# A change to a kernel

A Trainium2 kernel in Tile for eight cores. Each change is traced through the code before it is run; then its result is given, and at the end why.

## The inputs

From the reference program:

~~~python
D_MODEL = 1024
BATCH = 1
SEQ = 256
DEPTH = 2
N_BRANCH = 4
BRANCH_WIDTH = 256
SGU_HEADS = 4
SGU_HEAD_DIM = BRANCH_WIDTH // SGU_HEADS
SGU_CHUNK = 128
CONV_WIDTH = 3
POOL_WINDOWS = (2, 4, 8, 16)
POOL_GROUPS = len(POOL_WINDOWS)
POOL_GROUP_DIM = BRANCH_WIDTH // POOL_GROUPS
GLA_HEADS = 4
GLA_DK = 32
GLA_DV = BRANCH_WIDTH // GLA_HEADS
GLA_RANK = 16
GLA_TAU = 16.0
GLA_CHUNK = 64
D_FF = 2816
N_EXPERTS = 8
TOP_K = 2
EPS = 1e-6
A_COLS = 2 * BRANCH_WIDTH
B_COLS = 3 * BRANCH_WIDTH
C_COLS = BRANCH_WIDTH
D_COLS = 2 * GLA_HEADS * GLA_DK + 2 * GLA_HEADS * GLA_DV + GLA_RANK
G_COLS = N_BRANCH * D_MODEL
IN_COLS = A_COLS + B_COLS + C_COLS + D_COLS + G_COLS
SPLITS = (A_COLS, A_COLS + B_COLS, A_COLS + B_COLS + C_COLS, A_COLS + B_COLS + C_COLS + D_COLS)
N_DENSE = (DEPTH + 1) // 2
N_MOE = DEPTH // 2
kernel_name = "hybrid_gated_multimixer_moe_trunk"
~~~

The reference program's inputs, by name, type and shape, before any split over the cores:

~~~text
x: bfloat16 [1, 256, 1024]
norm_mix: bfloat16 [2, 1024]
w_in: bfloat16 [2, 1024, 6416]
b_gate: bfloat16 [2, 4, 1024]
sgu_w: bfloat16 [2, 4, 128, 128]
sgu_b: bfloat16 [2, 4, 128]
sgu_norm: bfloat16 [2, 256]
conv_w: bfloat16 [2, 3, 256]
conv_b: bfloat16 [2, 256]
pool_w: bfloat16 [2, 4, 64, 64]
pool_scale: bfloat16 [2, 256]
gla_wg2: bfloat16 [2, 16, 128]
gla_bg: bfloat16 [2, 128]
gla_norm: bfloat16 [2, 64]
branch_proj: bfloat16 [2, 4, 256, 1024]
w_out: bfloat16 [2, 1024, 1024]
norm_ffn: bfloat16 [2, 1024]
ffn_w1: bfloat16 [1, 1024, 2816]
ffn_w3: bfloat16 [1, 1024, 2816]
ffn_w2: bfloat16 [1, 2816, 1024]
moe_router: bfloat16 [1, 1024, 8]
moe_w1: bfloat16 [1, 8, 1024, 2816]
moe_w3: bfloat16 [1, 8, 1024, 2816]
moe_w2: bfloat16 [1, 8, 2816, 1024]
final_norm: bfloat16 [1024]
~~~

## The kernel

This version passes the check below. Parts that the changes do not touch are left out, as marked.

~~~python
import ml_dtypes
import numpy as np
import concourse.bass as bass
from concourse import mybir
BF = mybir.dt.bfloat16
HF = mybir.dt.float16
F32 = mybir.dt.float32
ACT = mybir.ActivationFunctionType
OP = mybir.AluOpType
AX = mybir.AxisListType
GROUPS = [list(range(8))]
EPS = 1e-6
SH = ("core_a", "core_b", "hbm")
S, D, F = 256, 1024, 2816
FL = F // 8
CAP = 128
A0, B0, C0, D0, G0 = 0, 512, 1280, 1536, 2320
ET = mybir.EngineType
I32 = mybir.dt.int32
def input_shard_spec():
    return {
        "norm_ffn": (None, SH),
# ... lines 23 to 40 left out
    ident = (p == f).astype(np.float32)
    ones = np.ones((128, 128), np.float32)
    upper = (p <= f).astype(np.float32)
    iota = np.broadcast_to(np.arange(256)[None, :], (128, 256))
# ... lines 45 to 56 left out
def kernel(tc, ins, outs):
    nc = tc.nc
    with tc.manual_schedule(engines={ET.SP, ET.PE, ET.Activation, ET.DVE, ET.Pool}):
        _kernel(tc, nc, ins, outs[0])
def _kernel(tc, nc, ins, out):
# ... lines 62 to 64 left out
    sp, act, pe, dve, pool_e = nc.sync, nc.scalar, nc.tensor, nc.vector, nc.gpsimd
    def dep(a, b, sync=False):
        cls = mybir.DependencyClass.Sync if sync else mybir.DependencyClass.NoSync
        tc.add_manual_dep(a.ins, b.ins.name, mybir.DependencyInfo(cls, mybir.DependencyReason.DATA), reason="order")
    def flip(q):
        return q + 1 - (q % 2) * 2
    import contextlib
    with contextlib.ExitStack() as st:
        cpool = st.enter_context(tc.sbuf_pool(name="cpool", bufs=1))
        wpool = st.enter_context(tc.sbuf_pool(name="wpool", bufs=1))
        apool = st.enter_context(tc.sbuf_pool(name="apool", bufs=1))
        tpool = st.enter_context(tc.sbuf_pool(name="tpool", bufs=1))
        tf = st.enter_context(tc.sbuf_pool(name="tf", bufs=12))
        tb = st.enter_context(tc.sbuf_pool(name="tb", bufs=7))
        psum = st.enter_context(tc.psum_pool(name="psum", bufs=8))
        def ps(name, dtype=F32):
            return psum.tile([128, 512 if dtype == F32 else 1024], dtype, name=name, tag="ps")
        def tft(name):
            return tf.tile([128, S], F32, name=name, tag="tf")
        stream = []
        LEAD = 1.8
        def wdma(out_, in_, us, gate=True):
            d = sp.dma_start(out=out_, in_=in_)
            if gate:
                t, j = 0.0, len(stream) - 1
                while j >= 0 and t < LEAD:
                    t += stream[j][1]
                    j -= 1
                if j >= 0:
                    dep(d, stream[j][0], sync=True)
            stream.append((d, us))
            return d
        def load_branch_w(l):
            w = ins["w_in"][l].rearrange("(k p) n -> p k n", p=128)
            wb = wpool.tile([128, 8, 448], BF, name=f"wb{l}", tag="wb")
            pool_e.memset(wb[:, :, 144:160], 0.0)
            def ld(a, z, src, n=None):
                wdma(wb[:, :, a:z], w[:, :, src if n is None else bass.ds(src, n)], 0.73 if z - a > 32 else 0.45, l > 0)
# ... lines 103 to 117 left out
        def load_gate_w(l):
            w = ins["w_in"][l].rearrange("(k p) n -> p k n", p=128)
            wg = wpool.tile([128, 4, 8, 128], BF, name=f"wg{l}", tag="wg")
            for i in range(4):
                for j in range(2):
                    load_small(1)
                    wdma(
                        wg[:, i, 4 * j : 4 * j + 4], w[:, 4 * j : 4 * j + 4, bass.ds(pid_s * 128 + (G0 + i * D), 128)], 0.73
                    )
            return wg
        def load_proj_w(l):
            wp = wpool.tile([128, 8, 128], BF, name=f"wp{l}", tag="wp")
            for i in range(4):
                wdma(wp[32 * i : 32 * i + 32], ins["branch_proj"][l, i].rearrange("(r c) n -> c r n", c=32), 0.36)
            return wp
        def load_out_w(l):
            t = wpool.tile([128, 8, 128], BF, name=f"wo{l}", tag="wo")
            v_ = ins["w_out"][l].rearrange("(k p) n -> p k n", p=128)
            return t, [(t[:, 4 * j : 4 * j + 4], v_[:, 4 * j : 4 * j + 4], 0.73) for j in range(2)]
        x_tok = apool.tile([128, 2, D], BF, name="x_tok", tag="big1")
        const = cpool.tile([128, const_np.shape[1]], HF, name="const")
# ... lines 139 to 143 left out
        ident = const[:, 0:128]
        ones = const[:, 128:256]
        upper = const[:, 256:384]
        onup = const[:, 128:384].rearrange("p (a t) -> p a t", a=2)
        iota = const[:, 384:640]
        rep4 = const[:, 640:768]
        mh = cpool.tile([128, 2], F32, name="mh")
        dve.memset(mh[:], -0.5)
        warm = cpool.tile([128, 1], F32, name="warm")
        dve.memset(warm[:], 0.0)
        zer = cpool.tile([128, S], F32, name="zer")
        dve.memset(zer[:], 0.0)
        rown = cpool.tile([8, 128], BF, name="rown")
        act.dma_start(out=rown[:], in_=ins["norm_mix"][0].rearrange("(k p) -> k p", p=128))
        rowa = cpool.tile([10, 128], BF, name="rowa")
        rowb = cpool.tile([12, 128], BF, name="rowb")
        rowc = cpool.tile([5, 128], BF, name="rowc")
        wb, wg, wp, wo = [None, None], [None, None], [None, None], [None, None]
        wg2 = cpool.tile([16, 2, 32], BF, name="wg2")
        band = cpool.tile([128, 2, 256], HF, name="band")
        sgw = cpool.tile([128, 2, 128], BF, name="sgw")
        sgb = cpool.tile([1, 2, 128], BF, name="sgb")
        sgn = cpool.tile([128, 2, 32], BF, name="sgn")
        pw = cpool.tile([64, 2, 32], BF, name="pw")
        rt = cpool.tile([128, 8], BF, name="rt")
        oh8 = cpool.tile([128, 8], HF, name="oh8")
        x_own = apool.tile([128, 2, 128], BF, name="x_own")
        wg2r = cpool.tile([16, 2, 4, 32], BF, name="wg2r")
        cx = cpool.tile([128, S + 2], HF, name="cx")
        cs = cpool.tile([128, 2], F32, name="cs")
        halfc = cpool.tile([128, 2, 32], BF, name="halfc")
        ident32 = cpool.tile([128, 128], F32, name="ident32")
        ones32 = cpool.tile([128, 128], F32, name="ones32")
# ... lines 177 to 211 left out
        def load_small(n):
            with nc.allow_non_contiguous_dma(reason="small parameter loads"):
                for _ in range(min(n, len(small))):
                    o_, i_ = small.pop(0)
                    sp.dma_start(out=o_, in_=i_)
# ... lines 217 to 220 left out
        zdum = zer[:].bitcast(HF)
        def keep_warm(n):
            p = ps("pdum")
            for _ in range(n):
                pe.matmul(p[:, 0:512], zdum[:, 0:128], zdum[:, 0:512], start=True, stop=True)
        act.activation(warm[:], warm[:], ACT.Softplus)
        keep_warm(8)
        identb = cpool.tile([128, 128], BF, name="identb")
# ... lines 229 to 231 left out
        g0f = cpool.tile([128, 8], F32, name="g0f")
        dve.tensor_copy(g0f[:], pta[:, 0:8])
        ss0 = cpool.tile([128, 2], F32, name="ss0")
        junk = apool.tile([128, D], BF, name="junk", tag="junk")
        act.activation(junk[:], x_tok[:, 0], ACT.Square, accum_out=ss0[:, 0:1])
        act.activation(junk[:], x_tok[:, 1], ACT.Square, accum_out=ss0[:, 1:2])
        hT = apool.tile([128, 8, S], HF, name="hT0", tag="xa")
# ... lines 239 to 249 left out
        def make_r(name, ss):
            r = tpool.tile([128, 6], F32, name=f"r_{name}", tag="r4")
            dve.tensor_scalar(r[:, 0:2], ss, 1.0 / D, EPS, OP.mult, OP.add)
            pool_e.tensor_tensor(r[:, 0:2], r[:, 0:2], mh[:], OP.pow)
            dve.tensor_scalar(r[:, 4:6], ss, EPS / D, EPS * EPS, OP.mult, OP.add)
            dg = None
            if name != "f0":
                dg = tft(f"dg_{name}")
                dve.tensor_scalar(dg[:, 0:128], ident32[:], r[:, 0:1], None, OP.mult)
                act.activation(dg[:, 128:256], ident32[:], ACT.Copy, scale=r[:, 1:2])
            dve.tensor_tensor(r[:, 2:4], r[:, 0:2], r[:, 0:2], OP.mult)
            return r, dg
        def make_prb(name, dg):
            p = ps(f"prb_{name}")
            pe.matmul(p[:, 0:S], ones32[:], dg[:], start=True, stop=True)
            return p
        def make_rb(name, p):
            rb = tpool.tile([128, S], F32, name=f"rb_{name}", tag="rb")
            act.copy(rb[:], p[:, 0:S])
            return rb
        class Group:
            def __init__(self, *outs):
                self.outs = outs
                self.block = tc.collective(replica_groups=GROUPS, shared_outs=[o[:] for o in outs], sems=len(outs))
                self.cc = self.block.__enter__()
            def send(self, i, src, pat):
                if pat.startswith("all"):
                    return self.cc.remote_dma_broadcast_einops(
                        self.outs[i][:].rearrange("p r f -> p (r f)"),
                        src[:].rearrange("p r f -> p (r f)"),
                        remote_sem=self.cc.sems[i],
                        rearrange="R p (S f) -> S p (R f)",
                    )
                return self.cc.remote_dma_broadcast_einops(self.outs[i][:], src, remote_sem=self.cc.sems[i], repeat=pat)
            def wait(self, i, inc):
                self.cc.wait_inc(self.cc.sems[i], inc, acquire=[self.outs[i][:]])
                return self.outs[i]
            def allgather(self, i, src):
                return self.wait(i, self.send(i, src, "R p f -> S p R f"))
            def alltoall(self, i, src):
                return self.wait(i, self.send(i, src, "all"))
            def close(self):
                self.block.__exit__(None, None, None)
        def dest(name, tag, f=S, dtype=HF):
            return apool.tile([128, 8, f], dtype, name=name, tag=tag)
        def dest_s(name, w_=1):
            return apool.tile([128, 8, 2, w_], F32, name=f"ssa_{name}", tag=f"ssa{w_}")
        spin = cpool.tile([128, 1], F32, name="spin")
        def norm_exchange(name, gcol, grp, base, route=False, sums_first=False, warmers=8):
            xg = tb.tile([128, S], HF, name=f"xg_{name}", tag="tb")
            dve.tensor_scalar(xg[:], xres[:], pf[:, gcol : gcol + 1], None, OP.mult)
            sq = tb.tile([128, S], BF, name=f"sq_{name}", tag="tb")
# ... lines 302 to 305 left out
            if route:
# ... lines 307 to 311 left out
                xg = tpool.tile([128, 2, 128], HF, name="xtk")
# ... lines 313 to 316 left out
            ss1 = tpool.tile([128, 2, w_], F32, name=f"ss1_{name}", tag="ss1")
            sums = dve.tensor_copy(ss1[:], p1v)
            pat = "R p n f -> S p n R f" if route else "R p f -> S p R f"
            def send_x():
                return grp.send(base, xg[:], pat)
            def send_s():
                return grp.send(base + 1, ss1[:], "R p n f -> S p R n f")
            if route or sums_first:
                i1 = send_s()
                i0 = send_x()
                ssa = grp.wait(base + 1, i1)
                pool_e.memset(spin[:], 0.0)
                xa = grp.wait(base, i0)
            else:
                i0 = send_x()
                i1 = send_s()
                xa = grp.wait(base, i0)
                pool_e.memset(spin[:], 0.0)
                ssa = grp.wait(base + 1, i1)
            grp.close()
            ss = tpool.tile([128, 2, w_], F32, name=f"ss_{name}", tag="ss")
# ... lines 338 to 341 left out
        scT = cpool.tile([128, 2, S], HF, name="scT")
        sgwT, cdiag = [None, None], [None, None]
        C_G2, C_GG = 2.0 * 0.7978845608028654 * 0.044715, 1.0 / 0.044715
        def prep_bias():
            ptb = ps("ptb", BF)
            pe.transpose(ptb[:, 0:10], rowa[:], identb[0:10, 0:10])
            hbs = cpool.tile([128, 10], F32, name="hbs")
            dve.tensor_scalar(hbs[:, 0:2], ptb[:, 0:2], -1.0, None, OP.mult)
            dve.tensor_scalar(hbs[:, 2:10], ptb[:, 2:10], 0.5, None, OP.mult)
            return hbs
        pf = cpool.tile([128, 17], F32, name="pf")
        def prep_branch():
# ... lines 354 to 358 left out
            cd = cpool.tile([128, 6, 32], BF, name="cdiag")
# ... lines 360 to 365 left out
            t = cpool.tile([128, 2, 128], BF, name="sgwT")
# ... lines 367 to 375 left out
        def prep_gains():
            ptb = ps("ptd", BF)
            pe.transpose(ptb[:, 0:5], rowc[:], identb[0:5, 0:5])
            dve.tensor_copy(pf[:, 12:17], ptb[:, 0:5])
        hbs = xres = None
        def mixer(l, hT, r, dg, grp):
            nonlocal hbs, xres
            b, g = wb[l], wg[l]
            def tgroup(name, lhs, m):
                p = ps(name)
                for k in range(8):
                    pe.matmul(p[0:m, 0:S], lhs(k), hT[:, k], start=(k == 0), stop=(k == 7))
                return p
            y = apool.tile([128, S], HF, name=f"y{l}", tag="y")
            sg = apool.tile([128, 4, S], HF, name=f"sg{l}", tag="sg")
# ... lines 391 to 397 left out
            kq = tb.tile([128, S], HF, name=f"kq{l}", tag="tb")
# ... lines 399 to 403 left out
            glr = tpool.tile([16, S], HF, name=f"glr{l}", tag="glr")
# ... lines 405 to 415 left out
            def pv_mm(n):
                for k in range(8):
                    pe.matmul(
                        pvv[:, n], hT[:, k, n * 128 : n * 128 + 128], b[:, k, 256:448], start=(k == 0), stop=(k == 7)
                    )
# ... lines 421 to 437 left out
            vz = tpool.tile([128, 2, 128], HF, name=f"vz{l}", tag="vz")
# ... lines 439 to 441 left out
            vq = tpool.tile([128, 2, 64], F32, name=f"vq{l}", tag="vq")
# ... lines 443 to 447 left out
            gv = tpool.tile([128, 2, 64], HF, name=f"gv{l}", tag="gv")
# ... lines 449 to 459 left out
            v2 = tpool.tile([128, 2, 64], F32, name=f"v2{l}", tag="v2")
            dve.scalar_tensor_tensor(v2[:], vq[:], 1.0, v, OP.add, OP.mult)
            nv = tpool.tile([128, 2], F32, name=f"nv{l}", tag="nv")
            nrm = tpool.tile([128, 2], F32, name=f"nrm{l}", tag="nrm")
            jk = tpool.tile([128, 64], F32, name=f"jk{l}", tag="jk")
            uq = tft(f"uq{l}")
            def gate_mm(i):
                return tgroup(f"pgate{l}_{i}", lambda k: g[:, i, k], 128)
            def gate_part(i, p, ks):
                for k in ks:
                    pe.matmul(p[:, 0:S], g[:, i, k], hT[:, k], start=(k == 0), stop=(k == 7))
            def gate_ev(i, p):
                gs = tft(f"gs{l}_{i}")
                dve.tensor_tensor(gs[:], p[:, 0:S], rb[:], OP.mult)
                c = 2 + 4 * l + i
                act.activation(sg[:, i], gs[:], ACT.Tanh, scale=0.5, bias=hbs[:, c : c + 1])
            pg0 = gate_mm(0)
            pcs = []
            for n in range(4):
                pc = ps(f"pc{l}_{n}")
                pcs.append(pc)
                for s_ in range(n // 2 + 1):
                    m_ = 64 if n % 2 == 0 and s_ == n // 2 else 128
                    pe.matmul(
# ... lines 484 to 486 left out
                        start=True,
                        stop=True,
                        tile_position=(32 * n, 0),
                    )
            dve.tensor_tensor(scT[0:64, 0, 0:64], pcs[0][0:64, 0:64], upper[0:64, 0:64], OP.mult)
            dve.tensor_tensor(scT[:, 0, 64:128], pcs[1][:, 0:64], upper[:, 64:128], OP.mult)
            act.copy(scT[:, 0, 128:192], pcs[2][:, 0:64])
            for n in range(2):
# ... lines 495 to 498 left out
            )
            dve.tensor_tensor(scT[0:64, 1, 128:192], pcs[2][0:64, 64:128], upper[0:64, 0:64], OP.mult)
            dve.tensor_scalar(nv[:], nv[:], 1.0 / 256, EPS, OP.mult, OP.add)
            pool_e.tensor_tensor(nv[:], nv[:], mh[:], OP.pow)
            th = tft(f"th{l}")
            act.activation(th[:], p1s[:], ACT.Tanh, scale=0.5)
            pg1 = ps(f"pgate{l}_1")
            gate_part(1, pg1, range(4))
            pm = ps(f"pm{l}")
            for n in range(2):
                pe.matmul(pm[0:32, n * 128 : n * 128 + 128], ones[0:1, 0:32], sgb[:, l], start=(n == 0), stop=False)
            po = ps(f"po{l}")
            pe.matmul(po[:, 0:64], scT[:, 0, 0:128], gv[:, 0], start=True, stop=True)
            pe.matmul(po[:, 64:128], scT[:, 0, 128:256], gv[:, 0], start=True, stop=False)
            pe.matmul(po[:, 64:128], scT[:, 1, 128:256], gv[:, 1], start=False, stop=True)
            for n in range(2):
                act.activation(jk[:], po[:, n * 64 : n * 64 + 64], ACT.Square, accum_out=nrm[:, n : n + 1])
            dve.scalar_tensor_tensor(uq[0:32], uq[0:32], C_GG, p1s[0:32], OP.add, OP.mult)
            dve.scalar_tensor_tensor(nrm[:], nrm[:], 1.0 / 64, r[:, 4:6], OP.mult, OP.add)
            pool_e.tensor_tensor(nrm[:], nrm[:], mh[:], OP.pow)
            act.activation(th[0:32], uq[0:32], ACT.Tanh, scale=C_G2 / 2)
            pcv = ps(f"pcv{l}")
            for i in range(3):
# ... lines 522 to 528 left out
            pl = tpool.tile([64, S], HF, name=f"pl{l}", tag="pl")
            act.copy(pl[:], pp[0:64, 0:S])
            vn = tpool.tile([128, 2, 32], HF, name=f"vn{l}", tag="vn")
            for n in range(2):
                dve.scalar_tensor_tensor(vn[:, n], v2[:, n, 0:32], nv[:, n : n + 1], sgn[:, l], OP.mult, OP.mult)
            dve.scalar_tensor_tensor(y[32:64], pcv[32:64, 0:S], pf[32:64, l : l + 1], p1s[64:96], OP.add, OP.mult)
            for n in range(2):
                pe.matmul(pm[0:32, n * 128 : n * 128 + 128], vn[:, n], sgwT[l], start=False, stop=(n == 1))
            ur = tft(f"ur{l}")
            dve.scalar_tensor_tensor(ur[:], th[:], 1.0, p1s[:], OP.add, OP.mult)
            on = tpool.tile([128, 2, 32], HF, name=f"on{l}", tag="on")
            for n in range(2):
                act.activation(on[:, n], po[:, n * 64 : n * 64 + 32], ACT.Copy, scale=nrm[:, n : n + 1])
            gate_part(1, pg1, range(6, 7))
            pp2 = ps(f"pp2{l}")
            pe.matmul(pp2[64:96, 0:S], pw[:, l], pl[:], start=True, stop=True, tile_position=(0, 64))
            gate_part(1, pg1, range(7, 8))
            pg2 = ps(f"pgate{l}_2")
            gate_part(2, pg2, range(2))
            po2 = ps(f"po2{l}")
            for n in range(2):
                pe.matmul(po2[96:128, n * 128 : n * 128 + 128], on[:, n], ident, start=True, stop=True, tile_position=(0, 96))
            act.activation(y[64:96], pp2[64:96, 0:S], ACT.Copy, scale=pf[64:96, 8 + l : 9 + l])
            dve.tensor_scalar(ur[96:128], ur[96:128], pf[96:128, 10 + l : 11 + l], 0.5, OP.mult, OP.mult)
            dve.scalar_tensor_tensor(y[0:32], pm[0:32, 0:S], UFAC, ur[0:32], OP.mult, OP.mult)
# ... lines 554 to 559 left out
            for i in range(2, 4):
                dve.tensor_scalar(sg[:, i], sg[:, i], 1.0, None, OP.add)
            if l:
                mload(4, done)
            ya = grp.allgather(0, y[:])
            pj = [ps(f"pproj{l}_{i}") for i in range(4)]
            for rr in range(8):
                for i in range(4):
                    pe.matmul(
                        pj[i][:, 0:S],
                        wp[l][32 * i : 32 * i + 32, rr],
                        ya[32 * i : 32 * i + 32, rr],
                        start=(rr == 0),
                        stop=(rr == 7),
                        tile_position=(32 * i, 0),
                    )
            mm = [tb.tile([128, S], HF, name=f"m{l}_{i}", tag="tb") for i in range(4)]
            for i in range(2, 4):
                act.copy(mm[i][:], pj[i][:, 0:S])
            for i in range(2):
                dve.scalar_tensor_tensor(mm[i][:], sg[:, i], 1.0, pj[i][:, 0:S], OP.add, OP.mult)
            for i in range(2, 4):
                dve.tensor_tensor(mm[i][:], mm[i][:], sg[:, i], OP.mult)
            dve.tensor_tensor(mm[0][:], mm[0][:], mm[1][:], OP.add)
            dve.tensor_tensor(mm[2][:], mm[2][:], mm[3][:], OP.add)
            mg = tb.tile([128, S], HF, name=f"mg{l}", tag="tb")
            done = dve.tensor_tensor(mg[:], mm[0][:], mm[2][:], OP.add)
            if l:
                mload(3, done)
            if l == 0:
                xres = apool.tile([128, S], F32, name="xres")
                pt = ps("ptx", BF)
                for n in range(2):
                    pe.transpose(pt[:, n * 128 : n * 128 + 128], x_own[:, n], identb[:])
                act.copy(xres[:], pt[:, 0:256])
                prep_gains()
            keep_warm(8)
            pd = ps("pdum")
            for _ in range(10):
                pe.matmul(pd[:, 0:S], zdum[:, 0:128], mg[:], start=True, stop=True)
            ma = grp.allgather(1, mg[:])
            pw_ = ps(f"pwo{l}")
            for rr in range(8):
                pe.matmul(pw_[:, 0:S], wo[l][:, rr], ma[:, rr], start=(rr == 0), stop=(rr == 7))
            dve.scalar_tensor_tensor(xres[:], pw_[:, 0:S], 0.5, xres[:], OP.mult, OP.add)
        UFAC = 0.5
        w1 = wpool.tile([128, 8, FL], BF, name="w1", tag="fw1")
        w3 = wpool.tile([128, 8, FL], BF, name="w3", tag="fw3")
# ... lines 608 to 614 left out
        w2r = wpool.tile([128, 3, D], BF, name="w2r", tag="fw2")
# ... lines 616 to 618 left out
        def fload(n):
            for _ in range(min(n, len(fq))):
                wdma(*fq.pop(0))
        mw1 = wpool.tile([128, 8, F], BF, name="mw1")
        mw3 = wpool.tile([128, 8, F], BF, name="mw3")
# ... lines 624 to 634 left out
        def mload(n, after=None):
            for _ in range(min(n, len(mlist))):
                d = wdma(*mlist.pop(0))
                if after is not None:
                    dep(d, after, sync=True)
                    after = None
        r0, dg0 = make_r("x", ss0[:])
        pool_e.memset(scT[:], 0.0)
        with nc.allow_non_contiguous_dma(reason="small parameter loads"):
            gq.dma_start(out=rowc[0:2], in_=ins["norm_mix"][:, bass.ds(pid_g * 128, 128)])
            gq.dma_start(out=rowc[2:4], in_=ins["norm_ffn"][:, :])
            gq.dma_start(out=rowc[4:5], in_=ins["final_norm"].rearrange("(o p) -> o p", o=1))
            gq.dma_start(out=rt[:], in_=ins["moe_router"][0][bass.ds(pid_g * 128, 128)])
            gq.dma_start(out=oh8[:], in_=const_d[bass.ds(pid_g, 1), 0:8].rearrange("l c -> (l c)").partition_broadcast(128))
        wo[0], wol = load_out_w(0)
        for t in wol:
            wdma(*t)
        fload(100)
        wb[1] = load_branch_w(1)
        grp = Group(dest("ya0", "ya"), dest("ma0", "ma"), dest("xa_f0", "big1"), dest_s("f0"))
        mixer(0, hT, r0, dg0, grp)
        xa, _, r, dg = norm_exchange("f0", 14, grp, 2, warmers=5)
        grp = Group(dest("fin", "ya"), dest("xa_m1", "xa"), dest_s("m1"))
        rh = tpool.tile([128, 4], F32, name="rh")
        dve.tensor_scalar(rh[:], r[:, 0:4], 0.5, None, OP.mult)
        def ffn_mm(n, w):
            p = ps("pff")
            for k in range(8):
                pe.matmul(p[:, 0:FL], xa[:, k, n * 128 : n * 128 + 128], w[:, k], start=(k == 0), stop=(k == 7))
            return p
        fth = apool.tile([128, 2, FL], F32, name="fth", tag="ma")
        fav = apool.tile([128, 2, FL], HF, name="fav", tag="junk")
        favt = apool.tile([128, 2, 3, 128], HF, name="favt", tag="sg")
        def ffn_u(n, pa):
            th = fth[:, n]
            act.activation(th, pa[:, 0:FL], ACT.Tanh, scale=rh[:, n : n + 1])
            dve.scalar_tensor_tensor(th, th, 1.0, pa[:, 0:FL], OP.add, OP.mult)
            return th
        def ffn_v(n, u, pb_):
            av = fav[:, n]
            dve.scalar_tensor_tensor(av, u, rh[:, 2 + n : 3 + n], pb_[:, 0:FL], OP.mult, OP.mult)
            return av
        def ffn_t(n, av):
            p = ps(f"pav{n}", HF)
            for i, m in pieces:
                pe.transpose(p[0:m, i * 128 : i * 128 + 128], av[:, i * 128 : i * 128 + m], ident)
            t = favt[:, n]
            dve.tensor_copy(t[:, 0:2], p[:, 0:256].rearrange("p (i t) -> p i t", i=2))
            act.copy(t[0:96, 2], p[0:96, 256:384])
            return t
        def ffn_out(n, t, ds_):
            for d in ds_:
                for i, m in pieces:
                    a = (d % 2) * 256 + n * 128
                    pe.matmul(
                        pfs[d // 2][:, a : a + 128],
                        w2r[0:m, i, d * 128 : d * 128 + 128],
                        t[0:m, i],
                        start=(n == 0 and i == 0 and d % 2 == 0),
                        stop=(n == 1 and i == 2 and d % 2 == 1),
                    )
        pa0, pb0 = ffn_mm(0, w1), ffn_mm(0, w3)
        u0 = ffn_u(0, pa0)
        av0 = ffn_v(0, u0, pb0)
        pa1 = ffn_mm(1, w1)
        t0 = ffn_t(0, av0)
        u1 = ffn_u(1, pa1)
        pb1 = ffn_mm(1, w3)
        pfs = [ps(f"pfo{q}") for q in range(4)]
# ... lines 704 to 708 left out
        fpart = apool.tile([128, 8, S], HF, name="fpart", tag="big2")
        for q in range(4):
            for a, z in ((0, 2),) if q < 3 else ((0, 1), (1, 2)):
                o_ = fpart[:, 2 * q + a : 2 * q + z]
                i_ = pfs[q][:, a * 256 : z * 256].rearrange("p (a t) -> p a t", t=256)
                if (q + a) % 2 == 0:
                    act.copy(o_, i_)
                else:
                    dve.tensor_copy(o_, i_)
        wg[1] = load_gate_w(1)
        wp[1] = load_proj_w(1)
        wo[1], wol = load_out_w(1)
        wdma(*wol[0])
        mlist.insert(0, wol[1])
        fin = grp.alltoall(0, fpart)
        act.activation(warm[:], warm[:], ACT.Softplus)
        keep_warm(8)
        po = ps("pffn")
        for rr in range(8):
            pe.matmul(po[:, 0:S], ident, fin[:, rr], start=(rr == 0), stop=(rr == 7))
        dve.tensor_tensor(xres[:], xres[:], po[:, 0:S], OP.add)
        xa, sums, r, dg = norm_exchange("m1", 13, grp, 1, sums_first=True)
        grp = Group(
            dest("ya1", "ya"),
            dest("ma1", "ma"),
            apool.tile([128, 2, 8, 128], HF, name="xta", tag="big1"),
            dest_s("f1", 9),
        )
        mload(13, sums)
        mixer(1, xa, r, dg, grp)
        xta, lgs, sums = norm_exchange("f1", 15, grp, 2, route=True, warmers=0)
        pos_p = ps("ppos")
        banks = [ps(f"pe{i}") for i in range(6)]
        def zero(i):
            pe.matmul(banks[i][:, 0:512], zdum[:, 0:128], zdum[:, 0:512], start=True, stop=True)
        for i in range(6):
            zero(i)
        mload(100, sums)
        mw2 = []
        for i, t in enumerate(("mw2_0", "mw2_1", "fw1", "fw3", "fw2", "wb", "mw2_6", "wg")):
            a, z = (i * 3, min(22, i * 3 + 3)) if t != "mw2_6" else (18, 20)
            if t == "wg":
                a, z = 20, 22
            t = wpool.tile([128, z - a, D], BF, name=f"mw2_{i}", tag=t)
            for q in range(0, z - a, 2):
                n = min(2, z - a - q)
                wdma(t[:, q : q + n], m2v[:, a + q : a + q + n], 0.74 * n)
            mw2 += [t[:, q] for q in range(z - a)]
        rs = tpool.tile([128, 2], F32, name="rs")
        dve.tensor_scalar(rs[:], lgs[:, :, 0], 1.0 / D, EPS, OP.mult, OP.add)
        pool_e.tensor_tensor(rs[:], rs[:], mh[:], OP.pow)
        grp = Group(dest("pr_all", "ya"), dest("pa_all", "ma"), dest_s("fin"))
        lg = lgs[:, :, 1:9]
        lgm = tpool.tile([128, 2, 8], F32, name="lgm")
        dve.tensor_tensor(lgm[:], lg, oh8[:].unsqueeze(1).broadcast_to([128, 2, 8]), OP.mult)
        own = tpool.tile([128, 2], F32, name="own")
        dve.tensor_reduce(own[:], lgm[:], AX.X, OP.add)
        top = tpool.tile([128, 2, 8], F32, name="top")
        wk = tpool.tile([128, 2, 8], F32, name="wk")
        cmb = tpool.tile([128, 2], F32, name="cmb")
        msk = tpool.tile([128, 2], F32, name="msk")
        mskb = tpool.tile([128, 2], HF, name="mskb")
        for n in range(2):
            dve.max(top[:, n], lg[:, n, 0:8])
        dve.tensor_tensor(msk[:], own[:], top[:, :, 1], OP.is_ge)
        dve.tensor_copy(mskb[:], msk[:])
        pe.matmul(pos_p[:, 2:3], ones, mskb[:, 0:1], start=True, stop=False)
        pe.matmul(pos_p[:, 2:3], ones, mskb[:, 1:2], start=False, stop=True)
        pe.matmul(pos_p[:, 0:1], upper, mskb[:, 0:1], start=True, stop=True)
        pe.matmul(pos_p[:, 1:2], ones, mskb[:, 0:1], start=True, stop=False)
        pe.matmul(pos_p[:, 1:2], upper, mskb[:, 1:2], start=False, stop=True)
        pos = tpool.tile([128, 2], F32, name="pos")
        dve.tensor_scalar(pos[:], pos_p[:, 0:2], -1.0, None, OP.add)
        sr = tpool.tile([128, 2, CAP], HF, name="sr")
        sc = tpool.tile([128, 2, CAP], HF, name="sc")
        rm = tpool.tile([128, 2], F32, name="rm")
        dve.tensor_tensor(rm[:], rs[:, 0:2], msk[:], OP.mult)
        def one_hot(out_, p_, w_):
            for n in range(2):
                dve.tensor_scalar(out_[:, n], iota[:, 0:CAP], p_[:, n : n + 1], w_[:, n : n + 1], OP.is_equal, OP.mult)
        one_hot(sr, pos, rm)
        cnt = tpool.tile([128, 2], I32, name="cnt")
        dve.tensor_scalar(cnt[:, 0:1], pos_p[:, 2:3], 1.0, float(CAP), OP.max, OP.min)
        dve.tensor_copy(cnt[:, 1:2], pos_p[:, 2:3])
        ncol = pe.value_load(cnt[0:1, 0:1], min_val=1, max_val=CAP)
        shape = pe.shape_register(0)
        pe.move_shape([shape], [[(1, ncol)]])
        he = apool.tile([128, 8, CAP], BF, name="he", tag="junk")
        xtf = xta[:].rearrange("p n r f -> p n (r f)")
        def gather(sel):
            for k4 in range(4):
                pge = banks[k4][:, 256 : 256 + 2 * CAP]
                for a in range(2):
                    k = k4 * 2 + a
                    for n in range(2):
                        pe.matmul(
                            pge[:, a * CAP : a * CAP + CAP],
                            xtf[:, n, k * 128 : k * 128 + 128],
                            sel[:, n],
                            start=(n == 0),
                            stop=(n == 1),
                        )
                o_ = he[:, k4 * 2 : k4 * 2 + 2]
                i_ = pge.rearrange("p (a c) -> p a c", a=2)
                if k4 % 2 == 0:
                    dve.tensor_copy(o_, i_)
                else:
                    act.copy(o_, i_)
        gather(sr)
        dve.tensor_tensor(wk[:, :, 0], own[:], top[:, :, 0], OP.subtract)
        dve.tensor_tensor(wk[:, :, 1], top[:, :, 1], top[:, :, 0], OP.subtract)
        for n in range(2):
            dve.tensor_scalar(wk[:, n, 0:2], wk[:, n, 0:2], rs[:, n : n + 1], None, OP.mult)
        act.activation(wk[:, :, 2:4], wk[:, :, 0:2], ACT.Exp)
        dve.tensor_scalar(wk[:, :, 4], wk[:, :, 3], 1.0, None, OP.add)
        dve.reciprocal(wk[:, :, 4], wk[:, :, 4])
        dve.tensor_tensor(cmb[:], wk[:, :, 2], wk[:, :, 4], OP.mult)
        dve.tensor_tensor(cmb[:], cmb[:], msk[:], OP.mult)
        cT = tpool.tile([CAP, S], HF, name="cT")
        def combine_matrix():
            pct = ps("pct", HF)
            for n in range(2):
                pe.transpose(pct[0:CAP, n * 128 : n * 128 + 128], sc[:, n], ident)
            dve.tensor_scalar(cT[:], pct[0:CAP, 0:S], 0.5, None, OP.mult)
        ae0 = apool.tile([128, 16, CAP], HF, name="ae0", tag="hT")
        ae1 = apool.tile([128, 6, CAP], HF, name="ae1")
        ae = [ae0[:, i] if i < 16 else ae1[:, i - 16] for i in range(22)]
        ye = apool.tile([CAP, D], HF, name="ye", tag="sg")
        part = apool.tile([128, 8, S], HF, name="part", tag="big2")
        def hidden(w1_, w3_, ae_, pa, pb_, counted):
            for p, w in ((pa, w1_), (pb_, w3_)):
                for k in range(8):
                    o_, i_ = p[:, 0:CAP], he[:, k]
                    if counted:
                        o_, i_ = o_.shape_from_register(shape), i_.shape_from_register(shape)
                    pe.matmul(o_, w(k), i_, start=(k == 0), stop=(k == 7))
            sl = tpool.tile([128, CAP], F32, name="esl", tag=f"esl{hidden.turn % 2}")
            hidden.turn += 1
            act.activation(sl[:], pa[:, 0:CAP], ACT.Tanh, scale=0.5)
            dve.scalar_tensor_tensor(sl[:], sl[:], 1.0, pa[:, 0:CAP], OP.add, OP.mult)
            dve.tensor_tensor(ae_, sl[:], pb_[:, 0:CAP], OP.mult)
        hidden.turn = 0
        def up(py, js):
            for i, j in js:
                pe.matmul(py[j][0:CAP, 0:512], ae[i], mw2[i][:, j * 512 : j * 512 + 512], start=(i == 0), stop=(i == 21))
        def ye_out(py):
            for q in range(4):
                o_, i_ = ye[:, q * 256 : q * 256 + 256], py[q // 2][0:CAP, q % 2 * 256 : q % 2 * 256 + 256]
                if q % 2 == 0:
                    dve.tensor_copy(o_, i_)
                else:
                    act.copy(o_, i_)
        def scatter(more):
            for m2 in range(4):
                pq = ps(f"psc{m2}")
                for a in range(2):
                    m = m2 * 2 + a
                    pe.matmul(pq[:, a * 256 : a * 256 + 256], ye[:, m * 128 : m * 128 + 128], cT[:], start=True, stop=True)
                o_ = part[:, m2 * 2 : m2 * 2 + 2]
                i_ = pq[:, 0:512].rearrange("p (a t) -> p a t", a=2)
                if more:
                    dve.tensor_tensor(o_, i_, o_, OP.add)
                elif m2 % 2 == 0:
                    dve.tensor_copy(o_, i_)
                else:
                    act.copy(o_, i_)
        for i in range(22):
            cols = slice(i * 128, i * 128 + 128)
            hidden(
                lambda k: mw1[:, k, cols], lambda k: mw3[:, k, cols], ae[i], banks[2 * ((i + 1) % 3)], banks[2 * ((i + 1) % 3) + 1], True
            )
            if i == 3:
                one_hot(sc, pos, cmb)
            if i == 8:
                combine_matrix()
        py = [ps("py0"), ps("py1")]
        up(py, [(i, j) for i in range(22) for j in range(2)])
        ye_out(py)
        scatter(False)
        total = nc.values_load(cnt[0:1, 1:2], min_val=0, max_val=S)
        for q in range(1, -(-S // CAP)):
            with tc.If(total > q * CAP):
                dve.tensor_scalar(pos[:], pos[:], -float(CAP), None, OP.add)
                one_hot(sr, pos, rm)
                one_hot(sc, pos, cmb)
                combine_matrix()
                banks[:] = [ps(f"pge{i}") for i in range(4)]
                gather(sr)
                for t, n0, n1 in ((ae0, 0, 16), (ae1, 16, 22)):
                    with tc.For_i(n0, n1) as i:
                        hidden(
                            lambda k: mw1[:, k, bass.ds(i * 128, 128)],
                            lambda k: mw3[:, k, bass.ds(i * 128, 128)],
                            t[:, bass.ds(i - n0, 1)].rearrange("p o c -> p (o c)"),
                            ps("pe0"),
                            ps("pe1"),
                            False,
                        )
                py = [ps("py0"), ps("py1")]
                up(py, [(i, j) for i in range(22) for j in range(2)])
                ye_out(py)
                scatter(True)
        pr_all = grp.alltoall(0, part)
        keep_warm(8)
        pf_ = ps("pfin")
        for r in range(8):
            pe.matmul(pf_[:, 0:S], ident, pr_all[:, r], start=(r == 0), stop=(r == 7))
        dve.tensor_tensor(xres[:], xres[:], pf_[:, 0:S], OP.add)
        xg = tb.tile([128, S], HF, name="xgf", tag="tb")
        dve.tensor_scalar(xg[:], xres[:], pf[:, 16:17], None, OP.mult)
        sq = tb.tile([128, S], BF, name="sqf", tag="tb")
        act.activation(sq[:], xres[:], ACT.Square)
        pss = ps("pssf")
        for n in range(2):
            pe.matmul(pss[:, n : n + 1], sq[:, n * 128 : n * 128 + 128], ones[:, 0:1], start=True, stop=True)
        ptx = ps("ptf", HF)
        for n in range(2):
            pe.transpose(ptx[:, n * 128 : n * 128 + 128], xg[:, n * 128 : n * 128 + 128], ident)
        pays = tpool.tile([128, 2, 1], F32, name="pays")
        act.copy(pays[:, :, 0], pss[:, 0:2])
        pay = tb.tile([128, S], HF, name="pay", tag="tb")
        dve.tensor_copy(pay[:], ptx[:, 0:256])
        i2 = grp.send(2, pays[:], "R p n f -> S p R n f")
        i1 = grp.send(1, pay[:], "R p f -> S p R f")
        ssa = grp.wait(2, i2)
        ssf = tpool.tile([128, 2], F32, name="ssf")
        dve.tensor_reduce(ssf[:], ssa[:, :, :, 0].rearrange("p r n -> p n r"), AX.X, OP.add)
        rf = tpool.tile([128, 2], F32, name="rf")
        dve.tensor_scalar(rf[:], ssf[:], 1.0 / D, EPS, OP.mult, OP.add)
        pool_e.tensor_tensor(rf[:], rf[:], mh[:], OP.pow)
        pa_all = grp.wait(1, i1)
        grp.close()
        ot = apool.tile([128, 2, 8, 128], BF, name="ot", tag="big1")
        dve.tensor_scalar(ot[:, 0], pa_all[:, :, 0:128], rf[:, 0:1], None, OP.mult)
        act.activation(ot[:, 1, 0:4], pa_all[:, 0:4, 128:256], ACT.Copy, scale=rf[:, 1:2])
        dve.tensor_scalar(ot[:, 1, 4:8], pa_all[:, 4:8, 128:256], rf[:, 1:2], None, OP.mult)
        for n in range(2):
            (sp if n == 0 else act).dma_start(
                out=out[0, n * 128 : n * 128 + 128, :], in_=ot[:, n].rearrange("p r f -> p (r f)")
            )
~~~

## The check

Each version is built for the chip and then run in the instruction-level simulator with its race detector on. The run must end, and the outputs must be finite and agree with the reference within bounds. A version can fail by a data race, a semaphore race, a deadlock, NaN or inf, wrong values, a read of memory that it has not written, or a refusal by the build. The simulator fills memory that was never written with NaN and refuses most reads of bytes that still belong to an earlier tile. Tile gives a tile its slot at its first write; tiles of one tag take their slots in the order in which the code first writes them, while other ready work may be reordered; a deadlock over slots is found when the kernel is built.

## Change 1, to the kernel above

~~~diff
--- before.py
+++ after.py
@@ -750,21 +750,21 @@
             if t == "wg":
                 a, z = 20, 22
             t = wpool.tile([128, z - a, D], BF, name=f"mw2_{i}", tag=t)
-            for q in range(0, z - a, 2):
-                n = min(2, z - a - q)
+            step = 1 if i == 7 else 2
+            for q in range(0, z - a, step):
+                n = min(step, z - a - q)
                 wdma(t[:, q : q + n], m2v[:, a + q : a + q + n], 0.74 * n)
             mw2 += [t[:, q] for q in range(z - a)]
         rs = tpool.tile([128, 2], F32, name="rs")
         dve.tensor_scalar(rs[:], lgs[:, :, 0], 1.0 / D, EPS, OP.mult, OP.add)
         pool_e.tensor_tensor(rs[:], rs[:], mh[:], OP.pow)
-        grp = Group(dest("pr_all", "ya"), dest("pa_all", "ma"), dest_s("fin"))
         lg = lgs[:, :, 1:9]
         lgm = tpool.tile([128, 2, 8], F32, name="lgm")
         dve.tensor_tensor(lgm[:], lg, oh8[:].unsqueeze(1).broadcast_to([128, 2, 8]), OP.mult)
         own = tpool.tile([128, 2], F32, name="own")
         dve.tensor_reduce(own[:], lgm[:], AX.X, OP.add)
         top = tpool.tile([128, 2, 8], F32, name="top")
-        wk = tpool.tile([128, 2, 8], F32, name="wk")
+        wk = tpool.tile([128, 2, 9], F32, name="wk")
         cmb = tpool.tile([128, 2], F32, name="cmb")
         msk = tpool.tile([128, 2], F32, name="msk")
         mskb = tpool.tile([128, 2], HF, name="mskb")
@@ -787,9 +787,8 @@
             for n in range(2):
                 dve.tensor_scalar(out_[:, n], iota[:, 0:CAP], p_[:, n : n + 1], w_[:, n : n + 1], OP.is_equal, OP.mult)
         one_hot(sr, pos, rm)
-        cnt = tpool.tile([128, 2], I32, name="cnt")
+        cnt = tpool.tile([128, 1], I32, name="cnt")
         dve.tensor_scalar(cnt[:, 0:1], pos_p[:, 2:3], 1.0, float(CAP), OP.max, OP.min)
-        dve.tensor_copy(cnt[:, 1:2], pos_p[:, 2:3])
         ncol = pe.value_load(cnt[0:1, 0:1], min_val=1, max_val=CAP)
         shape = pe.shape_register(0)
         pe.move_shape([shape], [[(1, ncol)]])
@@ -815,26 +814,58 @@
                 else:
                     act.copy(o_, i_)
         gather(sr)
-        dve.tensor_tensor(wk[:, :, 0], own[:], top[:, :, 0], OP.subtract)
-        dve.tensor_tensor(wk[:, :, 1], top[:, :, 1], top[:, :, 0], OP.subtract)
-        for n in range(2):
-            dve.tensor_scalar(wk[:, n, 0:2], wk[:, n, 0:2], rs[:, n : n + 1], None, OP.mult)
-        act.activation(wk[:, :, 2:4], wk[:, :, 0:2], ACT.Exp)
-        dve.tensor_scalar(wk[:, :, 4], wk[:, :, 3], 1.0, None, OP.add)
-        dve.reciprocal(wk[:, :, 4], wk[:, :, 4])
-        dve.tensor_tensor(cmb[:], wk[:, :, 2], wk[:, :, 4], OP.mult)
-        dve.tensor_tensor(cmb[:], cmb[:], msk[:], OP.mult)
+        msk8 = tpool.tile([128, 2, 8], F32, name="msk8")
+        mskb8 = tpool.tile([128, 2, 8], HF, name="mskb8")
+        pos8 = tpool.tile([128, 2, 8], F32, name="pos8")
+        most = tpool.tile([128, 1], I32, name="most")
+        sc8 = apool.tile([128, 8, 2, CAP], HF, name="sc8", tag="xa")
+        cT8 = apool.tile([CAP, 8, S], HF, name="cT8", tag="big2")
+        pos8_p = ps("ppos8")
+        p8 = pos8_p[:, 0:24].rearrange("p (n e) -> p n e", n=3)
+        def weights(step):
+            if step == 0:
+                dve.tensor_tensor(wk[:, :, 0:8], lg, top[:, :, 0:1].broadcast_to([128, 2, 8]), OP.subtract)
+                dve.tensor_tensor(wk[:, :, 8:9], top[:, :, 1:2], top[:, :, 0:1], OP.subtract)
+                dve.tensor_tensor(wk[:], wk[:], rs[:].unsqueeze(2).broadcast_to([128, 2, 9]), OP.mult)
+                act.activation(wk[:], wk[:], ACT.Exp)
+                dve.tensor_tensor(msk8[:], lg, top[:, :, 1:2].broadcast_to([128, 2, 8]), OP.is_ge)
+                dve.tensor_copy(mskb8[:], msk8[:])
+            elif step == 1:
+                pe.matmul(p8[:, 0], upper, mskb8[:, 0], start=True, stop=False)
+                pe.matmul(p8[:, 1], ones, mskb8[:, 0], start=False, stop=False)
+                pe.matmul(p8[:, 1], upper, mskb8[:, 1], start=False, stop=False)
+                for n in range(2):
+                    pe.matmul(p8[:, 2], ones, mskb8[:, n], start=False, stop=(n == 1))
+            elif step == 2:
+                dve.tensor_scalar(pos8[:], p8[:, 0:2], -1.0, None, OP.add)
+                dve.tensor_reduce(most[:], p8[:, 2], AX.X, OP.max)
+                dve.tensor_scalar(wk[:, :, 8:9], wk[:, :, 8:9], 1.0, None, OP.add)
+                dve.reciprocal(wk[:, :, 8:9], wk[:, :, 8:9])
+                dve.tensor_tensor(wk[:, :, 0:8], wk[:, :, 0:8], wk[:, :, 8:9].broadcast_to([128, 2, 8]), OP.mult)
+                dve.tensor_tensor(wk[:, :, 0:8], wk[:, :, 0:8], msk8[:], OP.mult)
+                dve.tensor_tensor(lgm[:], wk[:, :, 0:8], oh8[:].unsqueeze(1).broadcast_to([128, 2, 8]), OP.mult)
+                dve.tensor_reduce(cmb[:], lgm[:], AX.X, OP.add)
+            else:
+                for e in range(8):
+                    for n in range(2):
+                        dve.tensor_scalar(
+                            sc8[:, e, n],
+                            iota[:, 0:CAP],
+                            pos8[:, n, e : e + 1],
+                            wk[:, n, e : e + 1],
+                            OP.is_equal,
+                            OP.mult,
+                        )
         cT = tpool.tile([CAP, S], HF, name="cT")
-        def combine_matrix():
+        def combine_matrix(cT_, sc_):
             pct = ps("pct", HF)
             for n in range(2):
-                pe.transpose(pct[0:CAP, n * 128 : n * 128 + 128], sc[:, n], ident)
-            dve.tensor_scalar(cT[:], pct[0:CAP, 0:S], 0.5, None, OP.mult)
+                pe.transpose(pct[0:CAP, n * 128 : n * 128 + 128], sc_[:, n], ident)
+            act.activation(cT_, pct[0:CAP, 0:S], ACT.Copy, scale=0.5)
         ae0 = apool.tile([128, 16, CAP], HF, name="ae0", tag="hT")
         ae1 = apool.tile([128, 6, CAP], HF, name="ae1")
         ae = [ae0[:, i] if i < 16 else ae1[:, i - 16] for i in range(22)]
-        ye = apool.tile([CAP, D], HF, name="ye", tag="sg")
-        part = apool.tile([128, 8, S], HF, name="part", tag="big2")
+        ye = apool.tile([CAP, 8, 128], HF, name="ye", tag="sg")
         def hidden(w1_, w3_, ae_, pa, pb_, counted):
             for p, w in ((pa, w1_), (pb_, w3_)):
                 for k in range(8):
@@ -851,24 +882,22 @@
         def up(py, js):
             for i, j in js:
                 pe.matmul(py[j][0:CAP, 0:512], ae[i], mw2[i][:, j * 512 : j * 512 + 512], start=(i == 0), stop=(i == 21))
-        def ye_out(py):
+        def ye_out(py, ye):
             for q in range(4):
-                o_, i_ = ye[:, q * 256 : q * 256 + 256], py[q // 2][0:CAP, q % 2 * 256 : q % 2 * 256 + 256]
+                o_ = ye[q // 2][:, q % 2 * 2 : q % 2 * 2 + 2]
+                i_ = py[q // 2][0:CAP, q % 2 * 256 : q % 2 * 256 + 256].rearrange("p (r f) -> p r f", r=2)
                 if q % 2 == 0:
                     dve.tensor_copy(o_, i_)
                 else:
                     act.copy(o_, i_)
-        def scatter(more):
+        def scatter(part, ye):
             for m2 in range(4):
                 pq = ps(f"psc{m2}")
                 for a in range(2):
-                    m = m2 * 2 + a
-                    pe.matmul(pq[:, a * 256 : a * 256 + 256], ye[:, m * 128 : m * 128 + 128], cT[:], start=True, stop=True)
+                    pe.matmul(pq[:, a * 256 : a * 256 + 256], ye[m2 // 2][:, m2 % 2 * 2 + a], cT[:], start=True, stop=True)
                 o_ = part[:, m2 * 2 : m2 * 2 + 2]
                 i_ = pq[:, 0:512].rearrange("p (a t) -> p a t", a=2)
-                if more:
-                    dve.tensor_tensor(o_, i_, o_, OP.add)
-                elif m2 % 2 == 0:
+                if m2 % 2 == 0:
                     dve.tensor_copy(o_, i_)
                 else:
                     act.copy(o_, i_)
@@ -877,24 +906,25 @@
             hidden(
                 lambda k: mw1[:, k, cols], lambda k: mw3[:, k, cols], ae[i], banks[2 * ((i + 1) % 3)], banks[2 * ((i + 1) % 3) + 1], True
             )
-            if i == 3:
-                one_hot(sc, pos, cmb)
-            if i == 8:
-                combine_matrix()
+            if i in (3, 4, 6, 21):
+                weights({3: 0, 4: 1, 6: 2, 21: 3}[i])
         py = [ps("py0"), ps("py1")]
-        up(py, [(i, j) for i in range(22) for j in range(2)])
-        ye_out(py)
-        scatter(False)
-        total = nc.values_load(cnt[0:1, 1:2], min_val=0, max_val=S)
+        for i in range(22):
+            up(py, [(i, j) for j in range(2)])
+            if 8 <= i < 16:
+                combine_matrix(cT8[:, i - 8], sc8[:, i - 8])
+        ye_out(py, [ye[:, 0:4], ye[:, 4:8]])
+        total = nc.values_load(most[0:1, 0:1], min_val=0, max_val=S)
         for q in range(1, -(-S // CAP)):
             with tc.If(total > q * CAP):
                 dve.tensor_scalar(pos[:], pos[:], -float(CAP), None, OP.add)
                 one_hot(sr, pos, rm)
                 one_hot(sc, pos, cmb)
-                combine_matrix()
+                combine_matrix(cT[:], sc)
                 banks[:] = [ps(f"pge{i}") for i in range(4)]
                 gather(sr)
-                for t, n0, n1 in ((ae0, 0, 16), (ae1, 16, 22)):
+                aeb = apool.tile([128, 16, CAP], HF, name=f"aeb{q}", tag="hT")
+                for t, n0, n1 in ((aeb, 0, 16), (ae1, 16, 22)):
                     with tc.For_i(n0, n1) as i:
                         hidden(
                             lambda k: mw1[:, k, bass.ds(i * 128, 128)],
@@ -904,15 +934,31 @@
                             ps("pe1"),
                             False,
                         )
-                py = [ps("py0"), ps("py1")]
-                up(py, [(i, j) for i in range(22) for j in range(2)])
-                ye_out(py)
-                scatter(True)
-        pr_all = grp.alltoall(0, part)
-        keep_warm(8)
+                ae[0:16] = [aeb[:, i] for i in range(16)]
+                pyb = [ps("pyb0"), ps("pyb1")]
+                up(pyb, [(i, j) for i in range(22) for j in range(2)])
+                yeb = [tf.tile([CAP, 4, 128], HF, name=f"yeb{q}_{j}", tag="tf") for j in range(2)]
+                ye_out(pyb, yeb)
+                part = apool.tile([128, 8, S], HF, name=f"part{q}", tag="xa")
+                scatter(part, yeb)
+                grp = Group(dest(f"pm_all{q}", "hT"))
+                pm_all = grp.alltoall(0, part)
+                grp.close()
+                pf_ = ps("pmore")
+                for e in range(8):
+                    pe.matmul(pf_[:, 0:S], ident, pm_all[:, e], start=(e == 0), stop=(e == 7))
+                dve.tensor_tensor(xres[:], xres[:], pf_[:, 0:S], OP.add)
+        grp = Group(
+            apool.tile([CAP, 8, 128], HF, name="pr_all", tag="ya"),
+            dest("pa0", "ma", 128),
+            dest("pa1", "xa", 128),
+            dest_s("fin"),
+        )
+        pr_all = grp.alltoall(0, ye)
+        keep_warm(4)
         pf_ = ps("pfin")
-        for r in range(8):
-            pe.matmul(pf_[:, 0:S], ident, pr_all[:, r], start=(r == 0), stop=(r == 7))
+        for e in range(8):
+            pe.matmul(pf_[:, 0:S], pr_all[:, e], cT8[:, e], start=(e == 0), stop=(e == 7))
         dve.tensor_tensor(xres[:], xres[:], pf_[:, 0:S], OP.add)
         xg = tb.tile([128, S], HF, name="xgf", tag="tb")
         dve.tensor_scalar(xg[:], xres[:], pf[:, 16:17], None, OP.mult)
@@ -926,22 +972,25 @@
             pe.transpose(ptx[:, n * 128 : n * 128 + 128], xg[:, n * 128 : n * 128 + 128], ident)
         pays = tpool.tile([128, 2, 1], F32, name="pays")
         act.copy(pays[:, :, 0], pss[:, 0:2])
-        pay = tb.tile([128, S], HF, name="pay", tag="tb")
-        dve.tensor_copy(pay[:], ptx[:, 0:256])
-        i2 = grp.send(2, pays[:], "R p n f -> S p R n f")
-        i1 = grp.send(1, pay[:], "R p f -> S p R f")
-        ssa = grp.wait(2, i2)
+        pay = tb.tile([128, 2, 128], HF, name="pay", tag="tb")
+        for n in range(2):
+            dve.tensor_copy(pay[:, n], ptx[:, n * 128 : n * 128 + 128])
+        i2 = grp.send(3, pays[:], "R p n f -> S p R n f")
+        ix = [grp.send(1 + n, pay[:, n], "R p f -> S p R f") for n in range(2)]
+        ssa = grp.wait(3, i2)
         ssf = tpool.tile([128, 2], F32, name="ssf")
         dve.tensor_reduce(ssf[:], ssa[:, :, :, 0].rearrange("p r n -> p n r"), AX.X, OP.add)
         rf = tpool.tile([128, 2], F32, name="rf")
         dve.tensor_scalar(rf[:], ssf[:], 1.0 / D, EPS, OP.mult, OP.add)
         pool_e.tensor_tensor(rf[:], rf[:], mh[:], OP.pow)
-        pa_all = grp.wait(1, i1)
+        ot = apool.tile([128, 2, 8, 128], BF, name="ot", tag="big1")
+        for n in range(2):
+            pa = grp.wait(1 + n, ix[n])
+            dve.tensor_scalar(ot[:, n, 0:4], pa[:, 0:4], rf[:, n : n + 1], None, OP.mult)
+            act.activation(ot[:, n, 4:8], pa[:, 4:8], ACT.Copy, scale=rf[:, n : n + 1])
+            if n == 0:
+                pool_e.memset(spin[:], 0.0)
         grp.close()
-        ot = apool.tile([128, 2, 8, 128], BF, name="ot", tag="big1")
-        dve.tensor_scalar(ot[:, 0], pa_all[:, :, 0:128], rf[:, 0:1], None, OP.mult)
-        act.activation(ot[:, 1, 0:4], pa_all[:, 0:4, 128:256], ACT.Copy, scale=rf[:, 1:2])
-        dve.tensor_scalar(ot[:, 1, 4:8], pa_all[:, 4:8, 128:256], rf[:, 1:2], None, OP.mult)
         for n in range(2):
             (sp if n == 0 else act).dma_start(
                 out=out[0, n * 128 : n * 128 + 128, :], in_=ot[:, n].rearrange("p r f -> p (r f)")
~~~

### Trace

**Step 1. The hunks in order.**
- The `mw2` load uses `step = 1` for `i == 7` (tag "wg"); the early `Group` goes.
- `wk` grows to [128,2,9]; `cnt` shrinks to one column.
- `weights(step)` is new. It brings `msk8`, `mskb8`, `pos8`, `most`, `sc8` (tag "xa"), `cT8` (tag "big2") and PSUM tile `pos8_p`.
- `combine_matrix` takes arguments and evacuates on ScalarE.
- `ye` becomes [CAP,8,128]; `part` leaves "big2"; `ye_out` and `scatter` take lists.
- The hidden loop calls `weights` at i = 3, 4, 6, 21; the `up` loop makes transposes at i = 8..15.
- The `If` body uses `aeb`, `pyb`, `yeb`, `part1`, its own `Group` and `pm_all1`.
- The last `Group` opens after the `If`, with four outputs; `pfin` multiplies by `cT8`; the final gather is split by token half.

**Step 2. Weight load.** For i = 7, a, z = 20, 22, so q = 0, 1 with n = 1: rows 20 and 21. `mw2` still gets 22 entries. For i = 6, step 2 loads 18 and 19. Only the stream's gate positions move.

**Step 3. Do the eight positions share a bank safely?** `p8` covers columns 0..23 of one bank. `p8[:, 0]` has start=True, which clears the whole bank's bits over all four quadrants and sets columns 0..7. `p8[:, 1]` then arrives with start=False on clear bits: it overwrites, and the second matmul adds. `p8[:, 2]` likewise overwrites at n = 0 and adds at n = 1. The Trainium skill's PSUM page states this rule: without `first_mm`, a clear bit overwrites and a set bit accumulates. No later start=True touches this bank before the reads. The sums are right.

**Step 4. Weights by hand.** Step 0 forms exp((lg − top0)·rs) in columns 0..7 and exp((top1 − top0)·rs) in column 8. Step 2 adds 1 to column 8, inverts it, multiplies, then masks. For the own expert this is the old `cmb` formula, picked through `oh8` and summed over eight. Exponents are at most 0 with positive `rs`, so there is no overflow. All nine columns are written before `wk[:] * rs`. `lgm` is overwritten after its reader `own`. Each operand has at most one PSUM input: `p8[:, 0:2]` or `p8[:, 2]` alone.

**Step 5. `most`.** `dve.tensor_reduce(most[:], p8[:, 2], AX.X, OP.max)` reduces [128,8] to [128,1] in int32. The counts are whole numbers up to 256, exact in FP32. It is a max, not an accumulation; whether the builder has a dtype check on it is not visible. `values_load` reads it after step 2 wrote it.

**Step 6. PSUM slots: can the order deadlock?** Eight slots: `pos_p`, six `banks`, then `pos8_p`, first written at i = 4. `pos_p` is free after `pos` and `cnt`; `pos8_p` after i = 6. So `py0` and `py1` have two slots. Transposes at i = 8..15 need one slot each. Banks 4,5 end at hidden 19 ((19+1)%3 = 2), banks 0,1 at 20, banks 2,3 at 21; six slots come free without needing anything behind the transposes on PE. Each `pct` is freed by its ScalarE copy, which waits only for PE. No cycle.

**Step 7. `sc8`.** Sixteen DVE writes follow hidden 21's DVE work. The first reader is the transpose at `up` trip 8, the last at 15. Its size is 8·2·128·2 = 4096 B, equal to `xa_m1`, whose readers belong to mixer 1. Transposes write FP16 into an FP16 PSUM tile; 256 columns fit. `cT8` is 4096 B in the slot of `fpart`, whose send and waits are long past. All e = 0..7 are written before `pfin`.

**Step 8. Is the new combination the same sum?** `ye` slice S goes to core S and lands at row R, so `pr_all[:, e]` is [CAP slots, 128 own features] from expert e. `pfin` sums `pr_all[:, e].T @ cT8[:, e]`: [128, 256], start at 0, stop at 7. The sender's slot order comes from `pos_p`; the receiver's from `pos8`, with the same upper/ones formula. Could logits differ between cores and break slot order? `lgs` comes from `norm_exchange`, partly left out; own and peer positions were already used on gathered sums. Slots at or above the count: the banks were zeroed across 512 columns, so uncounted columns give finite zeros, and `cT8` rows there are zero. Tokens past slot 127 match no `iota`.

**Step 9. The `If`, one trip (q = 1).** The condition uses the maximum over experts of the gathered counts, so cores agree if their logits agree. `sc` and `cT` are written inside before use. `aeb` is filled by `For_i` 0..16, `ae1` by 16..22, then `ae[0:16]` points at `aeb` before `up`. `aeb` is first written inside a loop; how the builder places that slot is not shown. `yeb` halves are 4·128·2 = 1024 B, the `tf` slot size. `scatter` index: m2 = 0 → `ye[0][:, 0]`, m2 = 3, a = 1 → `ye[1][:, 3]`, feature chunk 7. `part1` takes "xa" after the last `sc8` transpose; `pm_all1` takes "hT" after `up(pyb)`. This block closes before the last `Group` opens, so the blocks do not nest. The second part is added to `xres` and the first part later: linear, no double count.

**Step 10. Does the moved `Group` leave a destination unguarded?** `pr_all` reuses `ya1`, `pa0` the "ma" slot at 2048 B, `pa1` the "xa" slot after `sc8` or `part1`. Each is listed in `shared_outs` and acquired by its own `wait_inc`. Four outputs give four semaphores; sends use 0, 3, 1, 2 and waits the same indices with their own increments.

**Step 11. Output.** `pay[:, n]` is [128,128] and is sent to a [128,8,128] destination. `ot[:, n, 0:4]` and `4:8` cover all eight ranks before the DMA of half n. Reads happen after `wait(1 + n)`. `rf` is ready from the sums first. Both halves are closed by those waits.

**Step 12. Space.** Added: `msk8` 64, `mskb8` 32, `pos8` 64, `most` up to 32, `wk` up to 32 bytes more, about 224 B. The total cannot be formed with lines left out.

**Step 13. Weighing.** No certain fault appears. Remaining doubts are builder behaviour: a collective inside `tc.If`, `aeb` first written in `For_i`, the int32 max, and space. The riskiest new access is the read of `cT8` against `pr_all`, closed by `grp.alltoall(0, ye)` and the eight `combine_matrix(cT8[:, i - 8], sc8[:, i - 8])` calls. The forecast is a pass.

Verdict before the run: it passes the check (chance of passing: 75 in 100).

### Result

The version passed the check.

## Why change 1 passed

A near version deadlocked:

~~~text
concourse.bass_interp.DeadlockException: Deadlock detected!
Tile pct_1872 (needed by I-1866, BassTileConditionalBlock from kernel.py::918) is waiting for a slot of tag 'ps' of pool 'psum' (bufs=8); only 2 of that tag's slots are held (by py0_1774, py1_1775), but this control-flow block can't start until as many are free as its body uses.
If the tiles on a line above must be live at the same time, raise bufs= for their tag or give some of them another tag.
Core 0, ins I-2055, InstRemoteDMABroadcastHostgenTriggerAnt from kernel.py::274 deadlocked waiting for instruction I-2040, InstRemoteWaitInc from kernel.py::285 to start in instruction I-2055
[cut]
~~~

From that version to this one:

~~~diff
--- before.py
+++ after.py
@@ -883,7 +883,7 @@
             for i, j in js:
                 pe.matmul(py[j][0:CAP, 0:512], ae[i], mw2[i][:, j * 512 : j * 512 + 512], start=(i == 0), stop=(i == 21))
-        def ye_out(py):
+        def ye_out(py, ye):
             for q in range(4):
-                o_ = ye[:, 2 * q : 2 * q + 2]
+                o_ = ye[q // 2][:, q % 2 * 2 : q % 2 * 2 + 2]
                 i_ = py[q // 2][0:CAP, q % 2 * 256 : q % 2 * 256 + 256].rearrange("p (r f) -> p r f", r=2)
                 if q % 2 == 0:
@@ -891,9 +891,9 @@
                 else:
                     act.copy(o_, i_)
-        def scatter(part):
+        def scatter(part, ye):
             for m2 in range(4):
                 pq = ps(f"psc{m2}")
                 for a in range(2):
-                    pe.matmul(pq[:, a * 256 : a * 256 + 256], ye[:, m2 * 2 + a], cT[:], start=True, stop=True)
+                    pe.matmul(pq[:, a * 256 : a * 256 + 256], ye[m2 // 2][:, m2 % 2 * 2 + a], cT[:], start=True, stop=True)
                 o_ = part[:, m2 * 2 : m2 * 2 + 2]
                 i_ = pq[:, 0:512].rearrange("p (a t) -> p a t", a=2)
@@ -914,4 +914,5 @@
             if 8 <= i < 16:
                 combine_matrix(cT8[:, i - 8], sc8[:, i - 8])
+        ye_out(py, [ye[:, 0:4], ye[:, 4:8]])
         total = nc.values_load(most[0:1, 0:1], min_val=0, max_val=S)
         for q in range(1, -(-S // CAP)):
@@ -937,7 +938,8 @@
                 pyb = [ps("pyb0"), ps("pyb1")]
                 up(pyb, [(i, j) for i in range(22) for j in range(2)])
-                ye_out(pyb)
+                yeb = [tf.tile([CAP, 4, 128], HF, name=f"yeb{q}_{j}", tag="tf") for j in range(2)]
+                ye_out(pyb, yeb)
                 part = apool.tile([128, 8, S], HF, name=f"part{q}", tag="xa")
-                scatter(part)
+                scatter(part, yeb)
                 grp = Group(dest(f"pm_all{q}", "hT"))
                 pm_all = grp.alltoall(0, part)
@@ -953,5 +955,4 @@
             dest_s("fin"),
         )
-        ye_out(py)
         pr_all = grp.alltoall(0, ye)
         keep_warm(4)
~~~

The weakest place is PSUM tag `ps` at `tc.If(total > q * CAP)`. The message gives the rule here: this control-flow block cannot start until as many slots of tag `ps` are free as its body uses, at most the 8 that the tag has. The body makes 16 tiles of `ps`: `pct`, four `pge`, `pe0` and `pe1` once in each of its two `For_i` loops, `pyb0`, `pyb1`, four `psc`, `pmore`. With `bufs=8` and two held, 6 are free; the message shows that is too few.

In the near version `ye_out(py)` stood after the block. So `py0` and `py1` kept their slots until copies behind the block, and the block waited for those slots. The message names exactly these two holders. The lines about I-2055 and I-2040 are likely a consequence.

Here `ye_out(py, [ye[:, 0:4], ye[:, 4:8]])` stands before `total = nc.values_load(...)`. Its four copies are the last reads of `py0` and `py1`. The other earlier tiles (`banks`, `pos_p`, `pos8_p`, the eight `pct`) also have their last readers ahead of the block, so all 8 slots can come free.

The early copy makes `ye` live across the block. Hence `yeb` in `tf`: writing `ye` in the arm would send second-pass rows in `grp.alltoall(0, ye)` (not run).

On a chip. No chip run of this version is shown, and a pass in the simulator leaves that open.

The trace in hindsight. The forecast was right. Steps 3, 8 and 10 carried the arithmetic and the exchange, and their sums and indices hold on recount. So do the numbers of steps 6, 9 and 12: the hidden loop leaves banks 4,5 at 19, 0,1 at 20 and 2,3 at 21; `yeb` halves are 1024 B; step 12's growth is 224 B.

One clause of step 8 is false: before the change a core computed positions for its own expert alone, so peer positions were not "already used"; they are new in `pos8`. The conclusion of that step does not need the clause. Step 6 is incomplete: its "No cycle." covers only the hidden and `up` loops, and no step counted the `ps` slots that the `If` body needs or named the early `ye_out`. Step 9 met the block without that count.

The pass settles the doubts about the int32 max and space, and shows that the build accepts a collective inside `tc.If` and `aeb` first written in `For_i`. Whether the check's inputs gave an expert more than 128 tokens, so that the arm ran, is not shown. Step 8 rested partly on left-out `norm_exchange`; steps 5 and 9 left builder behaviour open.

To carry over. When a change adds or extends a Tile conditional block, list the tiles of each tag still awaiting a reader behind the block, and check that enough slots are free for the body. If a reader is moved ahead of the block, check that the body does not overwrite what it produced.
